# A change to a kernel

A Trainium2 kernel in raw Bass. Each change is traced through the code before it is run; then its result is given, and at the end why.

## The inputs

From the reference program:

~~~python
D_MODEL = 1024
BATCH = 1
SEQ = 512
DEPTH = 2
DEC_BATCH = 8
DEC_SEQ = 8
PAST_LEN = 256
PAGE_SIZE = 128
HEAD_DIM = 64
CONV_K = 4
RMS_EPS = 1e-6
MLP_HIDDEN = 4 * D_MODEL
QUERY_BLOCK = 128
N_AB = (DEPTH + 1) // 2
N_CD = DEPTH // 2
SSM_HEADS = D_MODEL // 64
SSM_HEAD_DIM = 64
SSM_INNER = SSM_HEADS * SSM_HEAD_DIM
SSM_GROUPS = 2
SSM_STATE = 128
SSM_CONV_DIM = SSM_INNER + 2 * SSM_GROUPS * SSM_STATE
SSM_CHUNK = 128
NSA_HEADS = D_MODEL // 64
NSA_KV_HEADS = 2
NSA_REP = NSA_HEADS // NSA_KV_HEADS
NSA_BLOCK = 64
NSA_TOPK = 16
NSA_WINDOW = 512
NSA_CMP_HIDDEN = 256
GDN_HEADS = D_MODEL // 128
GDN_HEAD_DIM = 128
GDN_WIDTH = GDN_HEADS * GDN_HEAD_DIM
GDN_CHUNK = 64
DIL_PATTERNS = ((128, 1), (512, 4), (2048, 16))
DIL_GROUPS = len(DIL_PATTERNS)
DIL_HEADS_PER_GROUP = 8
AB_IN = SSM_INNER + SSM_CONV_DIM + SSM_HEADS + NSA_HEADS * HEAD_DIM + 6 * NSA_KV_HEADS * HEAD_DIM + 3 * NSA_HEADS
AB_MIX = SSM_INNER + NSA_HEADS * HEAD_DIM
NEG = -1e30
~~~

The reference program's inputs, by name, type and shape:

~~~text
x_prompt: float32 [1, 512, 1024]
x_sample: float32 [8, 8, 1024]
cache_ssm_conv: float32 [1, 8, 3, 1536]
state_ssm: float32 [1, 8, 16, 64, 128]
cache_nsa_kv: float32 [1, 20, 128, 4, 2, 64]
cache_nsa_win_kv: float32 [1, 8, 256, 2, 2, 64]
cache_gdn_conv: float32 [1, 8, 3, 3072]
state_gdn: float32 [1, 8, 8, 128, 128]
cache_dil0_kv: float32 [1, 8, 128, 2, 8, 64]
cache_dil1_kv: float32 [1, 8, 256, 2, 8, 64]
cache_dil2_kv: float32 [1, 8, 256, 2, 8, 64]
page_table: int32 [8, 2]
norm_mix_pre: float32 [2, 1024]
norm_mix_post: float32 [2, 1024]
norm_mlp_pre: float32 [2, 1024]
norm_mlp_post: float32 [2, 1024]
mlp_w1: float32 [2, 1024, 4096]
mlp_w2: float32 [2, 4096, 1024]
ab_w_in: float32 [1, 1024, 4416]
ab_w_out: float32 [1, 2048, 1024]
ssm_conv_w: float32 [1, 4, 1536]
ssm_conv_b: float32 [1, 1536]
ssm_dt_bias: float32 [1, 16]
ssm_a_log: float32 [1, 16]
ssm_d: float32 [1, 16]
ssm_norm_w: float32 [1, 1024]
nsa_pe_k: float32 [1, 64, 64]
nsa_pe_v: float32 [1, 64, 64]
nsa_ck_w1: float32 [1, 4096, 256]
nsa_ck_w2: float32 [1, 256, 64]
nsa_cv_w1: float32 [1, 4096, 256]
nsa_cv_w2: float32 [1, 256, 64]
cd_w_in: float32 [1, 1024, 8720]
cd_w_out: float32 [1, 1536, 1024]
gdn_conv_w: float32 [1, 4, 3072]
gdn_dt_bias: float32 [1, 8]
gdn_a_log: float32 [1, 8]
gdn_norm_w: float32 [1, 128]
~~~

## The kernel

This version passes the check below. Parts that the changes do not touch are left out, as marked.

~~~python
from contextlib import ExitStack, contextmanager
import numpy as np
import concourse.bass as bass
from concourse import mybir
F32 = mybir.dt.float32
F32R = mybir.dt.float32r
I32 = mybir.dt.int32
ALU = mybir.AluOpType
ACT = mybir.ActivationFunctionType
AX = mybir.AxisListType
P = 128
D = 1024
KT = D // P
SEQ = 512
NB, NS = 8, 8
TS = NB * NS
NT = SEQ // P
TT = NT + 1
TOK = SEQ + TS
HALF = TOK // 2
TP = TT * P
# ... lines 22 to 63 left out
def stage(nc, *names):
    at = nc.next_id()
    sems = [nc.alloc_semaphore(f"{name}_{at}") for name in names]
    with nc.Block(no_gpsimd_drain=True) as block:
        yield (block, *sems)
    nc.clear_and_free_semaphores(sems)
    nc.all_engine_barrier()
def bc(ap, axis, n):
    u = ap.unsqueeze(axis)
    shape = list(u.shape)
    shape[axis] = n
    return u.to_broadcast(shape)
# ... lines 76 to 80 left out
def plan_chunks(K):
    plan = []
    K.at = {}
    def cols(w, c0, n, units):
# ... lines 85 to 146 left out
    K.chunks = plan
    K.end, K.split_at, K.split_chunks = [], [], []
    done = 0
    for n, (_, _, units, split, _) in enumerate(plan):
# ... lines 151 to 155 left out
    K.hi_sent = K.lo_sent = 0
# ... lines 157 to 160 left out
    K.high_slot, K.high_free, held = [], [], {}
    for i, n in enumerate(K.split_chunks):
        at = i % (HIGHS + 2) if n in wide else i % HIGHS
# ... lines 164 to 171 left out
    at = K.high_slot[i]
    return K.WH[:, at, 0:used] if at < HIGHS else K.WX[:, at - HIGHS, 0:used]
def fill_ring(K, sp, last):
    while K.issued <= min(last, len(K.chunks) - 1):
# ... lines 176 to 178 left out
        kt, cols, _, _, parts = K.chunks[n]
        W = slot(K.WR, n, RING, kt, cols)
# ... lines 181 to 183 left out
def chunk_wait(K, pe, n):
    kt, cols = K.chunks[n][:2]
    pe.wait_ge(K.w_landed[n % RING], landed(K, n))
    return slot(K.WR, n, RING, kt, cols)
def split_high(K, act, last):
    while K.hi_sent < len(K.split_chunks) and K.split_chunks[K.hi_sent] <= last:
        i = K.hi_sent
        n = K.split_chunks[i]
        used = K.chunks[n][0] * K.chunks[n][1]
# ... lines 193 to 197 left out
def split_low(K, pool, last):
    while K.lo_sent < len(K.split_chunks) and K.split_chunks[K.lo_sent] <= last:
        i = K.lo_sent
        n = K.split_chunks[i]
        used = K.chunks[n][0] * K.chunks[n][1]
# ... lines 203 to 206 left out
def split_wait(K, pe, n):
    kt, cols = K.chunks[n][:2]
# ... lines 209 to 213 left out
    act.activation(ss, ss, ACT.Ln, scale=1.0 / n, bias=K.eps[0:ss.shape[0], :]).then_inc(link, 1)
    act.wait_ge(link, 1)
    return act.activation(ss, ss, ACT.Exp, scale=-0.5)
def half_of(b):
    return slice(b * HALF, (b + 1) * HALF)
def first_norm(nc, K, HW):
    XS = K.YT[:, 0:KT, :].rearrange("p k n -> p (k n)").rearrange("p (t d) -> p t d", t=TT)
    table = K.table
    with ExitStack() as ctx:
        SQ = ctx.enter_context(nc.sbuf_tensor("fn_sq", [P, 2, TOK], F32))
        SS = ctx.enter_context(nc.sbuf_tensor("fn_ss", [P, TOK], F32))
        RS = ctx.enter_context(nc.sbuf_tensor("fn_rs", [P, TOK], F32))
# ... lines 226 to 232 left out
            def _(sp):
                sp.wait_ge(K.table_in, 16)
                for b in range(NB):
                    for n in range(PAGES):
                        page = sp.value_load(table[0:1, b * PAGES + n:b * PAGES + n + 1], min_val=0,
                                             max_val=K.n_phys - 1)
                        sp.dma_start(K.past[b, n * PAGE:(n + 1) * PAGE, :],
                                     K.nsa_kv[0].rearrange("n r k g d -> n r (k g d)")[bass.ds(page, 1), :, :]
                                     .rearrange("n r c -> (n r) c")).then_inc(K.past_in, 16)
# ... lines 242 to 308 left out
            def _(pool):
                pool.memset(K.HT[:, :, TOK:TP], 0.0).then_inc(padded, 1)
                pool.wait_ge(padded, 1)
                pool.tensor_copy(K.HH[:, :, TOK:TP], K.HT[:, :, TOK:TP]).then_inc(padded, 1)
                pool.wait_ge(padded, 2)
                pool.tensor_copy(K.HTr[:, :, TOK:TP], K.HT[:, :, TOK:TP]).then_inc(padded, 1)
                split_low(K, pool, 0)
# ... lines 316 to 322 left out
def proj_matmuls(K, pe, W, mode, at, pair):
# ... lines 324 to 331 left out
        rows, n = TILES[at][1], wh.shape[2]
# ... lines 333 to 336 left out
def project(nc, K, name, units, masks=None, sync=None):
# ... lines 338 to 341 left out
    first = K.end[units[0][0] - 1]
    with stage(nc, f"{name}_act", f"{name}_dve") as (block, act_done, dve_done):
        sem = {"act": act_done, "dve": dve_done}
        @block.sync
        def _(sp):
            if sync:
                sync(sp, act_done, dve_done, done_by)
            fill_ring(K, sp, units[-1][0] + RING)
        @block.gpsimd
        def _(pool):
            if masks:
                masks.draw(pool)
            split_low(K, pool, units[-1][0] + 1)
        @block.tensor
        def _(pe):
            for i, (chunk, mode, at, eng, _) in enumerate(units):
                if i == 0 or units[i - 1][0] != chunk:
                    W = split_wait(K, pe, chunk)
                if i >= 4:
                    e = units[i - 4][3]
                    pe.wait_ge(sem[e], done_by[e][i - 3])
                proj_matmuls(K, pe, W, mode, at, i % 4).then_inc(K.mm, 1)
# ... lines 364 to 371 left out
        def _(act):
            evacuate(act, "act")
        @block.vector
        def _(dve):
            if masks:
                masks.build(K, dve)
            evacuate(dve, "dve")
# ... lines 379 to 384 left out
def initialise(nc, K):
    with ExitStack() as ctx:
        def tmp(name, shape, dt=I32):
            return ctx.enter_context(nc.sbuf_tensor(name, shape, dt))
# ... lines 389 to 399 left out
            def _(sp):
                XS = K.YT[:, 0:KT, :].rearrange("p k n -> p (k n)").rearrange("p (t d) -> p t d", t=TT)
                sp.dma_start(XS[:, 0:NT, :], K.x_prompt[0].rearrange("(t p) d -> p t d", p=P)).then_inc(K.x_in, 16)
                sp.dma_start(XS[0:TS, NT, :], K.x_sample.rearrange("b s d -> (b s) d")).then_inc(K.x_in, 16)
                fill_ring(K, sp, RING - 1)
            @block.scalar
            def _(act):
                for i, w in enumerate((K.norm_mix_pre[0], K.norm_mlp_pre[0], K.norm_mix_pre[1], K.norm_mlp_pre[1],
                                       K.norm_mix_post[0], K.norm_mlp_post[0], K.norm_mix_post[1], K.norm_mlp_post[1])):
                    act.dma_start(K.norm_rows[i * KT:(i + 1) * KT, :], w.rearrange("(k p) -> k p", p=P)).then_inc(K.small_in, 16)
                load_conv_rows(act, K, K.conv_rows, K.ssm_conv[0], K.ssm_conv_w[0], K.ssm_conv_b[0], [(0, 0, SCONV)], K.small_in)
                act.dma_start(K.table[:], K.page_table.rearrange("b n -> (b n)").unsqueeze(0)).then_inc(K.table_in, 16)
            @block.gpsimd
            def _(pool):
                pool.memset(K.eps[:], EPS).then_inc(x_zero, 1)
                pool.memset(K.ones[:], 1.0).then_inc(x_zero, 1)
                pool.iota(diff[:], [[1, P]], base=1024, channel_multiplier=-1).then_inc(iota_done, 1)
                pool.iota(fi[:], [[1, P]], base=0, channel_multiplier=0).then_inc(iota_done, 1)
                pool.iota(pi[:], [[0, P]], base=0, channel_multiplier=1).then_inc(iota_done, 1)
                pool.iota(cb[:], [[P, NT], [-HD, NBLK]], base=1 - HD, channel_multiplier=1).then_inc(iota_done, 1)
                pool.iota(selc[:], [[1, TS]], base=0, channel_multiplier=0).then_inc(iota_done, 1)
                pool.iota(step[:], [[0, 1]], base=0, channel_multiplier=1).then_inc(iota_done, 1)
# ... lines 422 to 455 left out
class SampleMasks:
    def __init__(self, nc, ctx, rows, groups):
        self.rows, self.groups = rows, groups
        self.own, self.own2, self.own3 = (ctx.enter_context(nc.sbuf_tensor(f"i{rows}_own{i}", [P, 15, NS], I32)) for i in range(3))
        self.step = ctx.enter_context(nc.sbuf_tensor(f"i{rows}_row", [P, 1], I32))
        self.drawn, self.link = (ctx.enter_context(nc.semaphore(f"{n}{rows}")) for n in ("own_drawn", "own_link"))
# ... lines 462 to 489 left out
class LevelMasks:
    def __init__(self, nc, ctx):
        self.diff, self.xr, self.fi, self.pi, self.t1, self.t2, self.lo = (
            ctx.enter_context(nc.sbuf_tensor(f"l_{n}", [P, P], I32)) for n in ("diff", "xr", "fi", "pi", "t1", "t2", "lo"))
        self.drawn, self.link = (ctx.enter_context(nc.semaphore(n)) for n in ("level_drawn", "level_link"))
# ... lines 495 to 508 left out
class DilatedMasks:
    def __init__(self, nc, ctx):
        def tmp(name, shape):
            return ctx.enter_context(nc.sbuf_tensor(f"j_{name}", shape, I32))
# ... lines 513 to 517 left out
        self.drawn, self.link = (ctx.enter_context(nc.semaphore(n)) for n in ("dil_drawn", "dil_link"))
# ... lines 519 to 559 left out
def load_conv_rows(eng, K, rows, hist_dram, w_dram, b_dram, cols, sem):
    nh = NB * (CONVK - 1)
    for to, at, n in cols:
        eng.dma_start(rows[0:nh, to:to + n], hist_dram[:, :, at:at + n].rearrange("b s c -> (b s) c")).then_inc(sem, 16)
        eng.dma_start(rows[nh:nh + CONVK, to:to + n], w_dram[:, at:at + n]).then_inc(sem, 16)
    if b_dram is not None:
        eng.dma_start(rows[nh + CONVK:nh + CONVK + 1, :], b_dram.unsqueeze(0)).then_inc(sem, 16)
def turn_conv_rows(K, pe, rows, bank, n_ch, n):
# ... lines 568 to 574 stand in the diff
    XW = 2 * (PW + NB * SW)
    XC = work[:, 0:XW].rearrange("p (s n) -> p s n", s=2)
# ... lines 577 to 584 stand in the diff
        @block.gpsimd
        def _(pool):
            for j in range(2):
                pool.memset(XC[:, j, 0:CONVK - 1], 0.0).then_inc(zeroed, 1)
            pool.memset(SX[:, :, TOK:TP], 0.0).then_inc(zeroed, 1)
            split_low(K, pool, last_chunk + 1)
        @block.tensor
        def _(pe):
# ... lines 593 to 601 stand in the diff
        @block.scalar
        def _(act):
            for u in range(n_ch):
                if u % 2 == 0:
                    split_high(K, act, first + u // 2 + 1)
                act.wait_ge(K.mm, before + u + 1)
                if u >= 2:
# ... lines 609 to 621 stand in the diff
            dve.wait_ge(zeroed, 3)
            n = 0
            for u in range(n_ch):
                dve.wait_ge(raw_ready, 4 * (u + 1))
                s = XC[:, u % 2, PW:].rearrange("p (b s) -> p b s", b=NB)
                dve.tensor_copy(keep[:, u, 0:3], XC[:, u % 2, PW - 3:PW])
                dve.tensor_copy(keep[:, u, 3:27].rearrange("p (b s) -> p b s", b=NB), s[:, :, NS:]).then_inc(kept, 1)
                if u >= 2:
                    dve.wait_ge(silu_done, u - 1)
                op = CO[:, u % 2, 0:SEQ]
                os_ = CO[:, u % 2, SEQ:].rearrange("p (b s) -> p b s", b=NB)
                for i in range(CONVK):
                    w = wT[:, u, i:i + 1]
                    xp, xs = XC[:, u % 2, i:i + SEQ], s[:, :, i:i + NS]
                    if i == 0:
                        if bias:
# ... lines 638 to 651 left out
def turn_kept(K, pe, keep, n_ch):
    for c in range(n_ch):
        last = pe.transpose(K.PS[0:27, 5 + c // 4, (c % 4) * P:(c % 4 + 1) * P], keep[:, c, :], K.ident[:])
    return last
def store_conv_state(K, sp, rows, out_p, out_s, cols):
    for to, at, n in cols:
        sp.dma_start(out_p[0, :, at:at + n], rows[0:3, to:to + n]).then_inc(K.state_out, 16)
        sp.dma_start(out_s[:, :, at:at + n].rearrange("b s c -> (b s) c"), rows[3:27, to:to + n]).then_inc(K.state_out, 16)
    K.n_state_out += 2 * len(cols)
# ... lines 661 to 677 left out
def ssm(nc, K, HW):
    NCH = SCONV // P
    with ExitStack() as ctx:
        def sb(name, shape):
            return ctx.enter_context(nc.sbuf_tensor(name, shape, F32))
        SX = sb("s_SX", [P, NCH, TP])
# ... lines 684 to 692 left out
        with ExitStack() as c2:
            keep = c2.enter_context(nc.sbuf_tensor("s_keep", [P, NCH, 27], F32))
            DTT = c2.enter_context(nc.sbuf_tensor("s_DTT", [SH, TP], F32))
            cols = [(0, 0, SCONV)]
# ... lines 697 to 704 left out
                def _(sp):
                    fill_ring(K, sp, K.at["dt"] + RING)
                    sp.wait_ge(kept_out, 3)
                    store_conv_state(K, sp, rows, K.o_ssm_conv_p[0], K.o_ssm_conv_s[0], cols)
                    sp.wait_ge(K.state_out, 16 * K.n_state_out)
                @block.gpsimd
                def _(pool):
                    pool.memset(DTT[:, TOK:TP], 0.0).then_inc(padded, 1)
                    split_low(K, pool, K.at["dt"] + 1)
# ... lines 714 to 766 left out
def ssd_tiles(nc, K, SX, Y, dt, la, dlast, acs, eacs, rowp, h0a):
    with ExitStack() as ctx:
        def sb(name, shape):
            return ctx.enter_context(nc.sbuf_tensor(name, shape, F32))
# ... lines 771 to 779 left out
        used = SX[:, 0:8, :].rearrange("p c n -> p (c n)")
        h0 = [ap.rearrange("p (q n) -> p q n", n=P) for ap in
# ... lines 782 to 784 left out
        with ExitStack() as c2:
# ... lines 786 to 789 left out
            with stage(nc, "tr_done", "x_copied", "ul_ready", "yd_ready", "tok_ready", "cb_done", "cb_masked", "r_done", "r_read",
# ... lines 791 to 800 left out
                def _(sp):
                    for b in range(2):
                        sp.dma_start(h0[b], request_state(K.state_ssm, b)).then_inc(K.h0_in[0], 16)
                    sp.wait_ge(tr_done, TT)
                    sp.wait_ge(diag_done, NT)
                    for b in range(2, NB):
                        sp.dma_start(h0[b], request_state(K.state_ssm, b)).then_inc(K.h0_in[1], 16)
# ... lines 808 to 876 left out
                def _(pool):
                    def gates(t, hq):
# ... lines 879 to 1092 left out
            def _(sp):
                sp.wait_ge(h_new, 1)
                sp.dma_start(K.o_ssm_p[0, 0].rearrange("(q e) p n -> (e p) q n", e=2),
                             Hout.rearrange("p (q n) -> p q n", q=HP)).then_inc(K.state_out, 16)
                for i in range(NB // 2):
                    sp.wait_ge(s_read, GROUPS * (i + 1))
                    for b in (2 * i, 2 * i + 1):
                        sp.dma_start(request_state(K.o_ssm_s, b), h0[b]).then_inc(K.state_out, 16)
                K.n_state_out += NB + 1
def ssm_gate(nc, K, Y, chunk):
    with ExitStack() as ctx:
# ... lines 1104 to 1106 left out
        before = K.end[chunk - 1]
        with stage(nc, "z_silu", "z_used") as (block, z_silu, z_used):
            @block.sync
            def _(sp):
                fill_ring(K, sp, chunk + 3 + RING)
                sp.wait_ge(K.state_out, 16 * K.n_state_out)
            @block.gpsimd
            def _(pool):
                masks.draw(pool)
                split_low(K, pool, chunk + 4)
            @block.tensor
            def _(pe):
                for i, (c, t) in enumerate(units):
                    if t == 0:
                        W = split_wait(K, pe, chunk + c)
                    if i >= 4:
                        pe.wait_ge(z_silu, i - 3)
                    proj_matmuls(K, pe, W, "N", t, i % 4).then_inc(K.mm, 1)
            @block.scalar
            def _(act):
                for i, (c, t) in enumerate(units):
                    if t == 0:
                        split_high(K, act, chunk + c + 1)
                    n = TILES[t][1]
                    act.wait_ge(K.mm, before + i + 1)
                    if i >= 2:
                        act.wait_ge(z_used, i - 1)
                    act.activation(SZ[0:n, i % 2, :], K.PS[0:n, 2 * (i % 4), 0:QW], ACT.Silu).then_inc(z_silu, 1)
            @block.vector
            def _(dve):
                masks.build(K, dve)
                for i, (c, t) in enumerate(units):
                    n = TILES[t][1]
                    y = Y[0:n, t, c * QW:(c + 1) * QW]
                    dve.wait_ge(z_silu, i + 1)
                    dve.tensor_tensor(y, y, SZ[0:n, i % 2, :], ALU.mult).then_inc(z_used, 1)
def ssm_norm(nc, K, Y):
    with ExitStack() as ctx:
        SQ = ctx.enter_context(nc.sbuf_tensor("n_sq", [P, D], F32))
        ss = ctx.enter_context(nc.sbuf_tensor("n_ss", [P, TT], F32))
        nw = ctx.enter_context(nc.sbuf_tensor("n_w", [P, KT], F32))
# ... lines 1148 to 1150 left out
            def _(act):
                act.dma_start(nw[:], K.ssm_norm_w[0].rearrange("(k p) -> p k", p=P),
                              allow_slow_non_contiguous=True).then_inc(nw_in, 16)
                for t in range(TT):
                    if t:
                        act.wait_ge(sq_done, t)
                    act.activation(SQ[:], Y[:, t, :], ACT.Square, accum_out=ss[:, t:t + 1]).then_inc(sq_done, 1)
                inv_rms(act, K, ss[:], D, sq_done, TT, rs_link).then_inc(rs_done, 1)
# ... lines 1159 to 1258 left out
    work = K.HF[:].rearrange("p k n -> p (k n)")
# ... lines 1260 to 1263 left out
    S = work[:, 1024:1536].rearrange("p (t h n) -> p t h n", t=NT, h=NH)
# ... lines 1265 to 1272 left out
        def _(sp):
            fill_ring(K, sp, chunk + 7 + RING)
        @block.scalar
        def _(act):
            def hidden(kv):
                act.wait_ge(K.mm, K.end[chunk + 4 * kv + 3])
                act.activation(HSr[:, kv, :], K.PS[0:R, 2 + kv, 0:QW], ACT.Silu).then_inc(hid_silu, 1)
            hidden(0)
            act.wait_ge(s_ready, 1)
            act.activation(flat, flat, ACT.Exp, scale=SCALE).then_inc(exp_done, 1)
            hidden(1)
# ... lines 1284 to 1402 left out
    rows = K.HF[:].rearrange("p k n -> p (k n)")[:, 1024 * b:1024 * (b + 1)] if b < 5 else \
# ... lines 1404 to 1412 left out
    N = len(units)
# ... lines 1414 to 1583 left out
    cols = (slice(NK + SBLK, FULL), slice(0, NK))
# ... lines 1585 to 1602 left out
            def _(pool):
                split_low(K, pool, K.at["mix", 0] + 1)
# ... lines 1605 to 1751 left out
def chain_rms(K, act, C, b, n):
    rs = K.PS[:, C.bank + b, 0:HALF]
    act.wait_ge(C.ones, n)
    act.activation(rs, rs, ACT.Ln, scale=1.0 / D, bias=K.eps[:]).then_inc(C.link, 1)
    act.wait_ge(C.link, n)
    act.activation(rs, rs, ACT.Exp, scale=-0.5).then_inc(C.rs, 1)
def chain_rms_both(K, act, C):
    rs = [K.PS[:, C.bank + b, 0:HALF] for b in range(2)]
    for b in range(2):
        act.wait_ge(C.ones, 2 + b)
        act.activation(rs[b], rs[b], ACT.Ln, scale=1.0 / D, bias=K.eps[:]).then_inc(C.link, 1)
    act.wait_ge(C.link, 3)
    for b in range(2):
        act.activation(rs[b], rs[b], ACT.Exp, scale=-0.5).then_inc(C.rs, 1)
def chain_x(K, dve, C, b, ks, n=None):
# ... lines 1767 to 1809 left out
def half_product(K, pe, out, wh, wl, c, b, C=None):
# ... lines 1811 to 1833 left out
def layer_tail(nc, K, layer, parts):
# ... lines 1835 to 1838 left out
    before = K.end[mix - 1]
# ... lines 1840 to 1843 left out
    def up_at(r, j):
        first = K.end[up0 + 2 * order.index((True, r)) - 1]
# ... lines 1846 to 1848 left out
    with ExitStack() as ctx:
        def sb(name, shape, dt=F32):
# ... lines 1851 to 1854 left out
        K.WX = sb("WX", [P, 2, KT * CW], F32R)
        AH, ACC = high_low("AH", [P, NA, TOK])
        SQ1 = sb("SQ1", [P, 2, 2, HALF])
        K.SS1, K.SS2 = sb("SS1", [P, 2, HALF]), sb("SS2", [P, 2, HALF])
        K.SQ2 = sb("SQ2", [P, 4, HALF])
# ... lines 1860 to 1866 left out
        with stage(nc, "a_high", "a_low", "x_back", "relu_done", "sq_done", "high_done", "low_done", "acc_done", "z_out",
# ... lines 1868 to 1891 left out
            def _(pe):
# ... lines 1893 to 1905 left out
                for q in range(3):
                    for c in range(NC):
                        W = split_wait(K, pe, mix + q * NC + c)
# ... lines 1909 to 1917 left out
                for b in range(2):
                    for c in range(NC):
                        W = split_wait(K, pe, mix + 3 * NC + c)
# ... lines 1921 to 2237 left out
def gdn(nc, K):
    with ExitStack() as ctx:
        def sb(name, shape):
            return ctx.enter_context(nc.sbuf_tensor(name, shape, F32))
        C = Ctx()
        C.beta, C.gcum, C.dl, C.beg, C.g = (sb(f"g_{n}", [P, TT, GH]) for n in ("beta", "gc", "dl", "beg", "g"))
        C.nw = sb("g_nw", [P, 1])
        HW = sb("g_HW", [P, 2, 12, NB * (CONVK - 1) + CONVK])
        rows = K.X[:, 0:1536]
        gdn_scalars(nc, K, K.at["ba"], C, HW)
        high = K.YT[:, 8:16, :].rearrange("p k n -> p (k n)")
        HH = GH // 2
        for p in range(2):
            with ExitStack() as c2:
                SX = c2.enter_context(nc.sbuf_tensor(f"g_SX{p}", [P, 3 * HH, TP], F32))
# ... lines 2253 to 2260 stand in the diff
                    for q in range(HH // 2):
                        gdn_pair(nc, K, C, SX, (high[:, 0:8 * TP].rearrange("p (s n) -> p s n", s=8), big[:]), S, q, HH * p)
                gdn_norm(nc, K, C, SX, high, HH, HH * p)
def gdn_scalars(nc, K, chunk, C, HW):
    U = TT * GH
    with ExitStack() as ctx:
        def sb(name, shape):
            return ctx.enter_context(nc.sbuf_tensor(name, shape, F32))
# ... lines 2269 to 2271 left out
        BAT = sb("h_BAT", [2 * GH, TP])
        masks = LevelMasks(nc, ctx)
        rows = [K.X[:, 1536 * p:1536 * (p + 1)] for p in range(2)]
        n_rows = NB * (CONVK - 1) + CONVK
        gf, gcf, dlf, bef, betaf = (x[:].rearrange("p t h -> p (t h)") for x in (C.g, C.gcum, C.dl, C.beg, C.beta))
        with stage(nc, "rows_in", "conv_in", "conv_turned", "padded", "ba_out", "ba_turned", "exp_in", "exp_out", "g_ready", "cum_mm",
# ... lines 2278 to 2280 left out
            def _(sp):
                fill_ring(K, sp, chunk + RING)
                sp.wait_ge(K.x_in, 48)
                for p in range(2):
                    load_conv_rows(sp, K, rows[p], K.gdn_conv[0], K.gdn_conv_w[0], None, gdn_cols(p), conv_in)
            @block.gpsimd
            def _(pool):
                pool.memset(BAT[:, TOK:TP], 0.0).then_inc(padded, 1)
                masks.draw(pool)
                split_low(K, pool, chunk + 1)
# ... lines 2291 to 2328 left out
            def _(dve):
# ... lines 2330 to 2338 left out
                do(dve.tensor_tensor(C.g[:], C.g[:], bc(rowp[:, 0, :], 1, TT), ALU.mult))
                dve.tensor_scalar(gf, gf, -1.0, None, ALU.mult).then_inc(g_ready, 1)
                dve.wait_ge(conv_turned, 1)
                for p in range(2):
                    dve.tensor_copy(HW[:, p].rearrange("p c n -> p (c n)"), K.PS[:, 5 + p, 0:12 * n_rows])
                dve.wait_ge(cum_mm, 1)
                do(dve.tensor_copy(gcf, K.PS[:, 3, 0:U]))
# ... lines 2346 to 2412 stand in the diff
    last_pair = 2 * pair + 2 == GH // 2
    B = []
    for a in range(2):
        b = Ctx()
# ... lines 2417 to 2423 stand in the diff
        b.S = S[:, heads[a], :]
        b.S0 = K.X[:, 1536 + D * a:1536 + D * (a + 1)].rearrange("p (b n) -> p b n", b=NB)
        h = heads[a]
        b.q, b.k, b.v = SX[:, h, :], SX[:, 4 + h, :], SX[:, 8 + h, :]
        b.kdec, b.vb, b.w, b.qg, b.O = b.k, b.v, b.LT, b.DT, b.q
        b.h = h_base + h
        b.bank = 4 * a
        b.A = K.PSF[:, 2048 * a:2048 * a + TP]
        b.Bp = K.PSF[:, 2048 * a + 1024:2048 * a + 1024 + TP]
        B.append(b)
    def t5(ap):
        return ap.rearrange("p (t n) -> p t n", n=P)
    def tile_(ap, t):
        return ap[:, t * P:(t + 1) * P]
    KS = range(1, LEVELS)
    pe_steps = (["R", "BR", "kk", "qk", "ktok", "vtok", "turnT"]
                + [x for k in KS for x in ([("X", k), ("TX", k), ("TXT", k)] if k < LEVELS - 1 else [("X", k), ("TXT", k)])]
# ... lines 2441 to 2450 stand in the diff
            block, pe0, pe1, act0, act1, dve0, dve1, pool0, pool1, s0_in, dve_link):
        pes, acts, dves, pools = (pe0, pe1), (act0, act1), (dve0, dve1), (pool0, pool1)
        @block.sync
        def _(sp):
            if pair:
                sp.wait_ge(K.state_out, 16 * K.n_state_out)
            for b in B:
                sp.dma_start(b.S0, K.state_gdn[0, :, b.h].rearrange("b k v -> k b v")).then_inc(s0_in, 16)
            for a, b in enumerate(B):
                sp.wait_ge(dves[a], DV[("S", NT - 1)])
                sp.dma_start(K.o_gdn_p[0, 0, b.h], b.S).then_inc(K.state_out, 16)
            for a, b in enumerate(B):
                sp.wait_ge(dves[a], DV["S0"])
                sp.dma_start(K.o_gdn_s[0, :, b.h].rearrange("b k v -> k b v"), b.S0).then_inc(K.state_out, 16)
# ... lines 2465 to 2475 stand in the diff
                    pool.wait_ge(dves[a], DV["LT"])
                    if k > 1:
                        pool.wait_ge(pes[a], PE[("X", k - 1)])
                    pool.tensor_tensor(t5(b.AL), t5(b.LT), bc(K.LV[:, k, :], 1, TT), ALU.mult).then_inc(pools[a], 1)
            for a, b in enumerate(B):
                pool.wait_ge(dves[a], DV["QKD"])
                pool.tensor_tensor(b.qg, b.q, b.E, ALU.mult).then_inc(pools[a], 1)
# ... lines 2483 to 2490 stand in the diff
                act.wait_ge(dves[a], DV["DT"])
                act.activation(b.E, b.A, ACT.Exp).then_inc(acts[a], 1)
                act.activation(b.DT, b.DT, ACT.Exp).then_inc(acts[a], 1)
            for a, b in enumerate(B):
                act.wait_ge(pes[a], PE["vtok"])
                for t in range(TT):
                    last = act.mul(tile_(b.vb, t), tile_(b.Bp, t), C.beta[:, t, b.h:b.h + 1])
                last.then_inc(acts[a], 1)
            for a, b in enumerate(B):
                act.wait_ge(pes[a], PE["turnT"])
                act.copy(b.TM, b.A).then_inc(acts[a], 1)
            for k in KS:
                for a, b in enumerate(B):
                    n = TP if k < 3 else SEQ
                    act.wait_ge(pes[a], PE[("X", k)])
# ... lines 2506 to 2511 left out
            for t in range(NT):
                for a, b in enumerate(B):
                    act.wait_ge(pes[a], PE[("vn", t)])
                    act.copy(tile_(b.TM, t), tile_(b.A, t)).then_inc(acts[a], 1)
            o = 1536
            for a, b in enumerate(B):
                f = K.PSF[:, 2048 * a + o:2048 * a + o + 512]
                act.wait_ge(pes[a], PE["svn"])
                act.copy(b.TM[:, SEQ:TOK], f[:, 256 + TS:256 + 2 * TS]).then_inc(acts[a], 1)
            for a, b in enumerate(B):
                f = K.PSF[:, 2048 * a + o:2048 * a + o + 512]
                act.wait_ge(pes[a], PE["svt"])
                act.copy(b.VN4, K.PS[0:TS, b.bank + 1, 0:P]).then_inc(acts[a], 1)
            for a, b in enumerate(B):
                f = K.PSF[:, 2048 * a + o:2048 * a + o + 512]
                act.wait_ge(pes[a], PE["so"])
                act.wait_ge(pools[a], PO["qg"])
                act.copy(b.O[:, 0:SEQ], b.Bp[:, 0:SEQ])
                act.copy(b.O[:, SEQ:TOK], f[:, 256:256 + TS]).then_inc(acts[a], 1)
# ... lines 2531 to 2539 stand in the diff
                dve.tensor_tensor(t5(b.DT), t5(b.DT), K.NM5, ALU.add).then_inc(dves[a], 1)
            for a, b in enumerate(B):
                dve.wait_ge(acts[a], AC["DT"])
                dve.wait_ge(pes[a], PE["BR"])
                dve.tensor_tensor(b.LT, b.Bp, b.DT, ALU.mult).then_inc(dves[a], 1)
                dve.wait_ge(dves[a], DV["LT1"])
                dve.wait_ge(pes[a], PE["kk"])
                dve.tensor_tensor(b.LT, b.LT, b.A, ALU.mult).then_inc(dves[a], 1)
            for a, b in enumerate(B):
                dve.wait_ge(pes[a], PE["qk"])
                dve.tensor_tensor(b.QKD, b.Bp, b.DT, ALU.mult).then_inc(dves[a], 1)
            for a, b in enumerate(B):
                dve.wait_ge(pools[a], PO["L0"])
                dve.tensor_tensor(t5(b.TT), bc(K.ident[:], 1, TT), t5(b.TT), ALU.subtract).then_inc(dves[a], 1)
# ... lines 2554 to 2581 left out
            for a, b in enumerate(B):
                dve.wait_ge(pes[a], PE["ss"])
                dve.tensor_tensor(b.S0, b.S0, K.PSF[:, 2048 * a:2048 * a + NB * P].rearrange("p (b n) -> p b n", b=NB),
                                  ALU.add).then_inc(dves[a], 1)
        @block.tensor
        def _(pe):
            def wide(a, out, lhs, rhs):
                pe.matmul(out[:, 0:SEQ], lhs, rhs[:, 0:SEQ], start=True, stop=True)
                return pe.matmul(out[:, SEQ:TP], lhs, rhs[:, SEQ:TP], start=True, stop=True)
            def tiles(out, lhs, rhs, n=TT):
                for t in range(n):
                    last = pe.matmul(tile_(out, t), tile_(lhs, t), tile_(rhs, t), start=True, stop=True)
                return last
            def turn(out, src):
                for t in range(TT):
# ... lines 2597 to 2607 stand in the diff
                tiles(b.A, b.k, b.k).then_inc(pes[a], 1)
            for a, b in enumerate(B):
                pe.wait_ge(dves[a], DV["LT1"])
                tiles(b.Bp, b.k, b.q).then_inc(pes[a], 1)
            for a, b in enumerate(B):
                pe.wait_ge(dves[a], DV["LT"])
                turn(b.A, b.k).then_inc(pes[a], 1)
                pe.wait_ge(dves[a], DV["QKD"])
                turn(b.Bp, b.v).then_inc(pes[a], 1)
            for a, b in enumerate(B):
                pe.wait_ge(dves[a], DV["tok"])
                turn(b.A, b.TT).then_inc(pes[a], 1)
            for k in KS:
# ... lines 2621 to 2683 left out
def dilated(nc, K):
    HP = DH // 2
    with ExitStack() as ctx:
        def sb(name, shape):
            return ctx.enter_context(nc.sbuf_tensor(name, shape, F32))
        K.MS = sb("MS", [P, OLD])
        K.HM = sb("HM", [P, 2])
# ... lines 2691 to 2702 left out
        KST = spare[:, 0:2 * DW].rearrange("p (s n) -> p s n", s=2)
# ... lines 2704 to 2713 left out
def dilated_keys(nc, K, chunk, KD, KST):
    units = [(c, t) for c in range(2 * DG) for t in range(TT)]
    before = K.end[chunk - 1]
    KS = KST.rearrange("p s (e n) -> p (s e) n", e=2)
    with stage(nc, "k_rows", "turned", "k_copied") as (block, k_rows, turned, k_copied):
# ... lines 2719 to 2730 left out
        def _(sp):
            for i, (c, t) in enumerate(units):
                if t == 0:
                    fill_ring(K, sp, chunk + c - 1 + RING)
                sp.wait_ge(k_rows, i + 1)
                for dst, p0, n in stores[i]:
                    sp.dma_start(dst, KS[p0:p0 + n, i % 4, :]).then_inc(K.keys_out[i % 4], 16)
                    K.n_keys_out[i % 4] += 1
            fill_ring(K, sp, chunk + 2 * DG - 1 + RING)
        @block.gpsimd
        def _(pool):
            split_low(K, pool, chunk + 2 * DG)
        @block.tensor
        def _(pe):
# ... lines 2745 to 2752 left out
            for i, (c, t) in enumerate(units):
                if t == 0:
                    W = split_wait(K, pe, chunk + c)
# ... lines 2756 to 2775 left out
        def _(dve):
            for i, (c, t) in enumerate(units):
                n = TILES[t][1]
                dve.wait_ge(turned, i + 1)
                dve.tensor_copy(KD[:, 2 * c:2 * c + 2, t * P:t * P + n],
                                K.PS[:, 6 + i % 2, 0:QW].rearrange("p (h n) -> p h n", h=2)[:, :, 0:n]).then_inc(k_copied, 1)
def dilated_prompt_heads(nc, K, q_tiles, KD, V, spare):
    HP = DH // 2
    units = [(hp, i) for hp in range(HP) for i in range(NT)]
    N = len(units)
    work = K.HT[:].rearrange("p k n -> p (k n)")
# ... lines 2787 to 2790 left out
    with ExitStack() as ctx:
        nm = ctx.enter_context(nc.sbuf_tensor("f_nm", [P, 3, 2], F32))
        sm = ctx.enter_context(nc.sbuf_tensor("f_sm", [P, 3, 2], F32))
# ... lines 2794 to 2932 left out
def dilated_sample(nc, K, q_tiles, KD, V, spare):
# ... lines 2934 to 2942 left out
    with ExitStack() as ctx:
        mx = ctx.enter_context(nc.sbuf_tensor("v_mx", [P, 2], F32))
        sm = ctx.enter_context(nc.sbuf_tensor("v_sm", [P, 2], F32))
# ... lines 2946 to 3110 left out
def build(nc, K, upto=99):
    with ExitStack() as ctx:
        def sb(name, shape, dt=F32):
# ... lines 3114 to 3116 left out
        K.n_phys = K.nsa_kv.shape[1]
        K.PS = ctx.enter_context(nc.psum_tensor("PS", [P, 8, 512], F32))
        K.PSF = K.PS[:].rearrange("p b n -> p (b n)")
# ... lines 3120 to 3122 left out
        K.X = sb("X", [P, KT * TP])
        K.XT = K.X[:].rearrange("p (k n) -> p k n", k=KT)
        K.HF, K.HH = sb2("HH", [P, KT, TP])
        K.HT, K.HTr = sb2("HT", [P, KT, TP])
        K.YT, K.YTr = sb2("YT", [P, 16, TP])
        K.WR, K.WRr = sb2("WR", [P, RING, KT * CW])
        K.WH = sb("WH", [P, HIGHS, KT * CW], F32R)
        K.eps = sb("eps", [P, 1])
        K.normT = sb("normT", [P, 8, KT])
        K.ident, K.ones, K.B8, K.CM = (sb(n, [P, P]) for n in ("ident", "ones", "B8", "CM"))
        UN = sb("UN", [P, 2 * TT * P])
        K.U5, K.NM5 = (UN[:, i * TT * P:(i + 1) * TT * P].rearrange("p (t n) -> p t n", t=TT) for i in range(2))
        K.MJ = UN[:]
        K.CV, K.CN = sb("CV", [P, NT, NBLK]), sb("CN", [P, NT, NBLK])
        K.R8, K.SELH = sb("R8", [8, P]), sb("SELH", [P, NH])
        K.SELC, K.SELT = sb("SELC", [P, NB, TS]), sb("SELT", [P, NB])
        K.MO = sb("MO", [P, 3, 15, NS])
        K.w_landed = [sem(f"w_landed{i}") for i in range(RING)]
        K.x_in, K.small_in, K.past_in, K.kept, K.state_out, K.weights_in = (
            sem(n) for n in ("x_in", "small_in", "past_in", "kept", "state_out", "weights_in"))
        K.n_weights_in = 0
        K.mm, K.hi, K.lo = (sem(n) for n in ("mm", "hi", "lo"))
        K.keys_out = [sem(f"keys_out{i}") for i in range(4)]
        K.request_in = sem("request_in")
        K.h0_in = [sem(f"h0_in{i}") for i in range(2)]
        K.rows_in, K.mlp_in, K.gates_in = sem("rows_in"), sem("nsa_mlp_in"), sem("gates_in")
        K.old_keys, K.old_values = ([sem(f"old_{n}{i}") for i in range(3)] for n in ("keys", "values"))
        K.n_state_out, K.n_keys_out = 0, [0] * 4
        K.issued = 0
        plan_chunks(K)
        K.x_mid = nc.dram_tensor("x_mid", (P, KT, TOK), F32).ap()
        K.table = sb("table", [1, NB * PAGES], I32)
        K.table_in = sem("table_in")
        YTF = K.YT[:].rearrange("p k n -> p (k n)")
        K.conv_rows, K.norm_rows = YTF[:, KT * TP:KT * TP + SCONV], YTF[0:8 * KT, KT * TP + SCONV:KT * TP + SCONV + P]
# ... lines 3158 to 3171 left out
            def _(sp):
                sp.wait_ge(K.kept, 64)
                sp.wait_ge(K.past_in, 16 * NB * PAGES)
                sp.wait_ge(K.state_out, 16 * K.n_state_out)
                for i in range(4):
                    sp.wait_ge(K.keys_out[i], 16 * K.n_keys_out[i])
                for n in range(K.issued - RING, K.issued):
                    sp.wait_ge(K.w_landed[n % RING], landed(K, n))
# ... lines 3180 to 3203 left out
    for name, shape in _OUTS:
        o[name] = nc.dram_tensor(f"out_{name}", shape, F32, kind="ExternalOutput").ap()
    K = Ctx()
# ... lines 3207 to 3210 left out
     K.gdn_dt_bias, K.gdn_a_log, K.gdn_norm_w) = (i[n] for n in _INS)
    K.dil = (d0, d1, d2)
# ... lines 3213 to 3215 left out
    K.o_dil_p, K.o_dil_s = (p0, p1, p2), (s0, s1, s2)
    K.past = nc.dram_tensor("past_rows", (NB, PAST, 4 * 2 * HD), F32).ap()
    K.gate_rows = nc.dram_tensor("gate_rows", (TS, 3 * NH), F32).ap()
# ... lines 3219 to 3221 left out
~~~

## The check

Each version is built for the chip and then run in the instruction-level simulator with its race detector on. The run must end, and the outputs must be finite and agree with the reference within bounds. A version can fail by a data race, a semaphore race, a deadlock, NaN or inf, wrong values, a read of memory that it has not written, or a refusal by the build. The simulator fills memory that was never written with NaN and refuses most reads of bytes that still belong to an earlier tile.

## Change 1, to the kernel above

~~~diff
--- before.py
+++ after.py
@@ -568,7 +568,7 @@
     for c in range(n_ch):
         last = pe.transpose(K.PS[:, bank, c * n:(c + 1) * n], rows[0:n, c * P:(c + 1) * P], K.ident[0:n, 0:n])
     return last
-def project_conv(nc, K, name, first, n_ch, HW, bias, SX, keep, work):
+def project_conv(nc, K, name, first, n_ch, HW, bias, SX, keep, work, RS=None):
     NHIST = NB * (CONVK - 1)
     wT = HW[:, :, NHIST:]
     PW, SW = CONVK - 1 + SEQ, CONVK - 1 + NS
@@ -577,8 +577,10 @@
     CO = work[:, XW:XW + 2 * TOK].rearrange("p (s n) -> p s n", s=2)
     before = K.end[first - 1] if first else 0
     last_chunk = first + n_ch // 2 - 1
+    n_sums, pairs = (0, 4) if RS is None else (RS.shape[1], 3)
     with stage(nc, f"{name}_raw", f"{name}_kept", f"{name}_tap", f"{name}_conv",
-               f"{name}_silu", f"{name}_zero") as (block, raw_ready, kept, tap, conv_done, silu_done, zeroed):
+               f"{name}_silu", f"{name}_zero", f"{name}_squared", f"{name}_summed", f"{name}_kept_sum") as (
+            block, raw_ready, kept, tap, conv_done, silu_done, zeroed, squared, summed, sum_kept):
         @block.sync
         def _(sp):
             fill_ring(K, sp, last_chunk + RING)
@@ -593,9 +595,16 @@
             for u in range(n_ch):
                 if u % 2 == 0:
                     W = split_wait(K, pe, first + u // 2)
-                if u >= 4:
-                    pe.wait_ge(raw_ready, 4 * (u - 3))
-                proj_matmuls(K, pe, W, "T", u % 2, u % 4).then_inc(K.mm, 1)
+                if u >= pairs:
+                    pe.wait_ge(raw_ready, 4 * (u - pairs + 1))
+                proj_matmuls(K, pe, W, "T", u % 2, u % pairs).then_inc(K.mm, 1)
+                if 0 <= u - 3 < n_sums:
+                    i = u - 3
+                    pe.wait_ge(squared, i + 1)
+                    if i:
+                        pe.wait_ge(sum_kept, i)
+                    pe.matmul(K.PS[:, 6, :], K.ones[:], RS[:, i, 0:SEQ], start=True, stop=True)
+                    pe.matmul(K.PS[:, 7, 0:TS], K.ones[:], RS[:, i, SEQ:TOK], start=True, stop=True).then_inc(summed, 1)
         def silu(act, u):
             act.wait_ge(conv_done, u + 1)
             act.activation(SX[:, u, 0:TOK], CO[:, u % 2, :], ACT.Silu).then_inc(silu_done, 1)
@@ -609,13 +618,20 @@
                     act.wait_ge(conv_done, u - 1)
                     act.wait_ge(kept, u - 1)
                 s = XC[:, u % 2, PW:].rearrange("p (b s) -> p b s", b=NB)
-                b = 2 * (u % 4)
+                b = 2 * (u % pairs)
                 act.copy(XC[:, u % 2, CONVK - 1:CONVK - 1 + HALF], K.PS[:, b, 0:HALF]).then_inc(raw_ready, 1)
                 act.copy(XC[:, u % 2, CONVK - 1 + HALF:PW], K.PS[:, b + 1, 0:SEQ - HALF]).then_inc(raw_ready, 1)
                 act.copy(s[:, :, CONVK - 1:], K.PS[:, b + 1, SEQ - HALF:HALF].rearrange("p (b s) -> p b s", b=NB)).then_inc(raw_ready, 1)
                 act.copy(s[:, :, 0:CONVK - 1], HW[:, u, 0:NHIST].rearrange("p (b s) -> p b s", b=NB)).then_inc(raw_ready, 1)
                 if u >= 1:
                     silu(act, u - 1)
+                if 0 <= u - 1 < n_sums:
+                    act.wait_ge(silu_done, u)
+                    act.activation(RS[:, u - 1, :], SX[:, u - 1, 0:TOK], ACT.Square).then_inc(squared, 1)
+                if 0 <= u - 4 < n_sums:
+                    act.wait_ge(summed, u - 3)
+                    act.copy(RS[:, u - 4, 0:SEQ], K.PS[:, 6, :])
+                    act.copy(RS[:, u - 4, SEQ:TOK], K.PS[:, 7, 0:TS]).then_inc(sum_kept, 1)
             silu(act, n_ch - 1)
         @block.vector
         def _(dve):
@@ -2253,8 +2269,9 @@
                 cols = gdn_cols(p)
                 with ExitStack() as c3:
                     keep = c3.enter_context(nc.sbuf_tensor(f"g_keep{p}", [P, 12, 27], F32))
-                    project_conv(nc, K, f"gconv{p}", K.at["gconv"] + 6 * p, 12, HW[:, p], False, SX, keep, high)
-                    gdn_l2norm(nc, K, SX, high, 2 * HH, HH, (keep, rows, cols))
+                    RS = c3.enter_context(nc.sbuf_tensor(f"g_RS{p}", [P, 2 * HH, TOK], F32))
+                    project_conv(nc, K, f"gconv{p}", K.at["gconv"] + 6 * p, 12, HW[:, p], False, SX, keep, high, RS)
+                    gdn_l2norm(nc, K, SX, RS, HH, keep, rows, cols, C, gates_and_betas(high), HH * p)
                 with ExitStack() as c3:
                     big = c3.enter_context(nc.sbuf_tensor(f"k_big{p}", [P, 8, TP], F32))
                     S = c3.enter_context(nc.sbuf_tensor(f"k_S{p}", [P, HH, P], F32))
@@ -2346,67 +2363,75 @@
                 dve.tensor_tensor(dlf, K.PS[:, 4, 0:U], gcf, ALU.subtract).then_inc(cum_out, 1)
                 dve.wait_ge(exp_out, 5)
                 dve.tensor_tensor(bef, betaf, eg[:], ALU.mult)
-def norm_over_partitions(nc, K, tiles, high, scale, apply, conv=None):
-    N = len(tiles)
-    RS = high[:, 0:N * TOK].rearrange("p (s n) -> p s n", s=N)
-    with stage(nc, "squared", "summed", "logged", "rs_ready", "used", "kept_turned", "kept_out") as (
-            block, squared, summed, logged, rs_ready, used, kept_turned, kept_out):
-        if conv:
-            keep, rows, cols = conv
-            @block.sync
-            def _(sp):
-                sp.wait_ge(kept_out, 3)
-                store_conv_state(K, sp, rows, K.o_gdn_conv_p[0], K.o_gdn_conv_s[0], cols)
-        else:
-            @block.sync
-            def _(sp):
-                sp.wait_ge(K.state_out, 16 * K.n_state_out)
+def gates_and_betas(high):
+    return [(high[:, (7 - 7 * a) * TP:(8 - 7 * a) * TP], high[:, (5 - 4 * a) * TP:(6 - 4 * a) * TP]) for a in range(2)]
+def gdn_l2norm(nc, K, SX, RS, n_q, keep, rows, cols, C, first, h0):
+    N = RS.shape[1]
+    with stage(nc, "logged", "rs_ready", "used", "kept_turned", "kept_out") as (
+            block, logged, rs_ready, used, kept_turned, kept_out):
+        @block.sync
+        def _(sp):
+            sp.wait_ge(kept_out, 3)
+            store_conv_state(K, sp, rows, K.o_gdn_conv_p[0], K.o_gdn_conv_s[0], cols)
         @block.tensor
         def _(pe):
-            if conv:
-                turn_kept(K, pe, keep, 12).then_inc(kept_turned, 1)
-            for i in range(N):
-                pe.wait_ge(squared, i + 1)
-                if i == 4:
-                    pe.wait_ge(logged, 2)
-                c = i % 4
-                pe.matmul(K.PS[:, c, :], K.ones[:], RS[:, i, 0:SEQ], start=True, stop=True)
-                pe.matmul(K.PS[:, 4, c * TS:(c + 1) * TS], K.ones[:], RS[:, i, SEQ:TOK], start=True, stop=True).then_inc(summed, 1)
+            turn_kept(K, pe, keep, 12).then_inc(kept_turned, 1)
+        @block.gpsimd
+        def _(pool):
+            for a, (gates, betas) in enumerate(first):
+                g, b = (ap.rearrange("p (t n) -> p t n", n=P) for ap in (gates, betas))
+                pool.tensor_tensor(g, K.U5, bc(C.g[:, :, h0 + a], 2, P), ALU.mult)
+                pool.tensor_tensor(b, bc(K.ident[:], 1, TT), bc(C.beta[:, :, h0 + a], 2, P), ALU.mult)
         @block.scalar
         def _(act):
-            for b in range(0, N, 4):
-                for i in range(b, b + 4):
-                    act.activation(RS[:, i, :], tiles[i], ACT.Square).then_inc(squared, 1)
-                act.wait_ge(summed, b + 4)
-                act.activation(RS[:, b:b + 4, 0:SEQ], K.PS[:, 0:4, :], ACT.Ln, scale=scale, bias=K.eps[:]).then_inc(logged, 1)
-                act.activation(RS[:, b:b + 4, SEQ:TOK], K.PS[:, 4, 0:4 * TS].rearrange("p (s n) -> p s n", s=4), ACT.Ln,
-                               scale=scale, bias=K.eps[:]).then_inc(logged, 1)
             for i in range(0, N, 2):
-                act.wait_ge(logged, 2 * (i // 4 + 1))
+                act.activation(RS[:, i:i + 2, :], RS[:, i:i + 2, :], ACT.Ln, scale=1.0, bias=K.eps[:]).then_inc(logged, 1)
+            for i in range(0, N, 2):
+                act.wait_ge(logged, i // 2 + 1)
                 act.activation(RS[:, i:i + 2, :], RS[:, i:i + 2, :], ACT.Exp, scale=-0.5).then_inc(rs_ready, 1)
         @block.vector
         def _(dve):
-            if conv:
-                dve.wait_ge(kept_turned, 1)
-                for i in range(3):
-                    dve.tensor_copy(rows[0:27, 512 * i:512 * (i + 1)], K.PS[0:27, 5 + i, :]).then_inc(kept_out, 1)
+            dve.wait_ge(kept_turned, 1)
+            for i in range(3):
+                dve.tensor_copy(rows[0:27, 512 * i:512 * (i + 1)], K.PS[0:27, 5 + i, :]).then_inc(kept_out, 1)
             for i in range(N):
+                x = SX[:, i, 0:TOK]
                 dve.wait_ge(rs_ready, i // 2 + 1)
-                apply(dve, i, RS[:, i, :]).then_inc(used, 1)
-def gdn_l2norm(nc, K, SX, high, n, n_q, conv):
-    tiles = [SX[:, i, 0:TOK] for i in range(n)]
-    norm_over_partitions(nc, K, tiles, high, 1.0, lambda dve, i, rs: dve.scalar_tensor_tensor(
-        tiles[i], tiles[i], P ** -0.5 if i < n_q else 1.0, rs, ALU.mult, ALU.mult), conv)
-def gdn_norm(nc, K, C, SX, high, n, h0):
-    tiles = [SX[:, i, 0:TOK] for i in range(n)]
-    with ExitStack() as ctx:
-        link = ctx.enter_context(nc.semaphore(f"norm_link{h0}"))
-        def apply(dve, i, rs):
-            dve.tensor_tensor(tiles[i], tiles[i], rs, ALU.mult).then_inc(link, 1)
-            dve.wait_ge(link, i + 1)
-            y = K.YT[:, h0 + i, 0:TOK]
-            return dve.scalar_tensor_tensor(y, tiles[i], C.nw[:, 0:1], y, ALU.mult, ALU.mult)
-        norm_over_partitions(nc, K, tiles, high, 1.0 / P, apply)
+                dve.scalar_tensor_tensor(x, x, P ** -0.5 if i < n_q else 1.0, RS[:, i, :], ALU.mult, ALU.mult).then_inc(used, 1)
+def gdn_norm(nc, K, C, SX, high, N, h0):
+    tiles = [SX[:, i, 0:TOK] for i in range(N)]
+    ys = [K.YT[:, h0 + i, 0:TOK] for i in range(N)]
+    RS = high[:, 0:N * TOK].rearrange("p (s n) -> p s n", s=N)
+    with stage(nc, "squared", "summed", "logged", "rs_ready", "gated", "used") as (
+            block, squared, summed, logged, rs_ready, gated, used):
+        @block.sync
+        def _(sp):
+            sp.wait_ge(K.state_out, 16 * K.n_state_out)
+        @block.tensor
+        def _(pe):
+            for i in range(N):
+                pe.wait_ge(squared, i + 1)
+                pe.matmul(K.PS[:, i, :], K.ones[:], RS[:, i, 0:SEQ], start=True, stop=True)
+                pe.matmul(K.PS[:, 4, i * TS:(i + 1) * TS], K.ones[:], RS[:, i, SEQ:TOK], start=True, stop=True).then_inc(summed, 1)
+        @block.scalar
+        def _(act):
+            for i in range(N):
+                act.activation(RS[:, i, :], tiles[i], ACT.Square).then_inc(squared, 1)
+            act.wait_ge(summed, N)
+            act.activation(RS[:, :, 0:SEQ], K.PS[:, 0:N, :], ACT.Ln, scale=1.0 / P, bias=K.eps[:])
+            act.activation(RS[:, :, SEQ:TOK], K.PS[:, 4, 0:N * TS].rearrange("p (s n) -> p s n", s=N), ACT.Ln,
+                           scale=1.0 / P, bias=K.eps[:]).then_inc(logged, 1)
+            act.wait_ge(logged, 1)
+            for i in range(N):
+                act.activation(RS[:, i, :], RS[:, i, :], ACT.Exp, scale=-0.5).then_inc(rs_ready, 1)
+        @block.vector
+        def _(dve):
+            for i in range(N):
+                dve.scalar_tensor_tensor(ys[i], tiles[i], C.nw[:, 0:1], ys[i], ALU.mult, ALU.mult).then_inc(gated, 1)
+            for i in range(N):
+                dve.wait_ge(gated, i + 1)
+                dve.wait_ge(rs_ready, i + 1)
+                dve.tensor_tensor(ys[i], ys[i], RS[:, i, :], ALU.mult).then_inc(used, 1)
 LEVELS = 7
 def gdn_pair(nc, K, C, SX, bigs, S, pair, h_base):
     heads = (2 * pair, 2 * pair + 1)
@@ -2417,7 +2442,7 @@
         b.big = big = bigs[a]
         tiles = [big[:, i, :] for i in range(8)]
         b.XS, b.AL, b.TM, b.E, b.DT, b.LT, b.QKD, b.TT = tiles
-        b.UG, b.IB = b.TT, b.LT
+        b.UG, b.IB = (b.TT, b.LT) if pair else gates_and_betas(bigs[0].rearrange("p s n -> p (s n)"))[a]
         b.VNm = big[0:TS, 0:2, :].rearrange("p s n -> p (s n)")[:, 0:NB * P].rearrange("p (b n) -> p b n", b=NB)
         b.VN4 = big[0:TS, 0:2, :].rearrange("p s n -> p (s n)")[:, NB * P:(NB + 1) * P]
         b.kbg = K.X[:, 3584 + TP * a:3584 + TP * (a + 1)]
@@ -2441,10 +2466,10 @@
                 + ["w"] + [x for t in range(NT) for x in (("vn", t), ("s", t))] + ["svn", "svt", "so", "ss"])
     act_steps = (["E", "DT", "vb", "TM"] + [("XS", k) for k in KS] + ["w"] + [("VN", t) for t in range(NT)]
                  + ["VT", "VN4", "O"])
-    dve_steps = (([] if pair else ["IB"]) + ["DT", "LT1", "LT", "QKD", "TT0", "tok"]
+    dve_steps = (["DT", "LT1", "LT", "QKD", "TT0", "tok"]
                  + [x for k in KS for x in ([("TM", k), ("TT", k)] if k < LEVELS - 1 else [("TT", k)])]
                  + [("S", t) for t in range(NT)] + ["VNm", "S0"])
-    pool_steps = ([] if pair else ["UG"]) + ["L0"] + [("AL", k) for k in KS] + ["qg"]
+    pool_steps = ["L0"] + [("AL", k) for k in KS] + ["qg"]
     at = [{s: i + 1 for i, s in enumerate(steps)} for steps in (pe_steps, act_steps, dve_steps, pool_steps)]
     PE, AC, DV, PO = at
     with stage(nc, "pe_0", "pe_1", "act_0", "act_1", "dve_0", "dve_1", "pool_0", "pool_1", "s0_in", "dve_link") as (
@@ -2465,11 +2490,9 @@
             K.n_state_out += 4
         @block.gpsimd
         def _(pool):
-            if pair == 0:
-                for a, b in enumerate(B):
-                    pool.tensor_tensor(t5(b.UG), K.U5, bc(C.g[:, :, b.h], 2, P), ALU.mult).then_inc(pools[a], 1)
             for a, b in enumerate(B):
                 pool.wait_ge(dves[a], DV["LT"])
+                pool.wait_ge(pes[1], PE["BR"])
                 pool.tensor_tensor(t5(b.TT), t5(b.LT), bc(K.LV[:, 0, :], 1, TT), ALU.mult).then_inc(pools[a], 1)
             for k in KS:
                 for a, b in enumerate(B):
@@ -2483,8 +2506,8 @@
             if not last_pair:
                 for a, b in enumerate(B):
                     pool.wait_ge(pes[a], PE["svn"])
-                    pool.tensor_tensor(t5(b.UG), K.U5, bc(C.g[:, :, b.h + 2], 2, P), ALU.mult)
-                    pool.tensor_tensor(t5(b.IB), bc(K.ident[:], 1, TT), bc(C.beta[:, :, b.h + 2], 2, P), ALU.mult)
+                    pool.tensor_tensor(t5(b.TT), K.U5, bc(C.g[:, :, b.h + 2], 2, P), ALU.mult)
+                    pool.tensor_tensor(t5(b.LT), bc(K.ident[:], 1, TT), bc(C.beta[:, :, b.h + 2], 2, P), ALU.mult)
         @block.scalar
         def _(act):
             for a, b in enumerate(B):
@@ -2531,9 +2554,6 @@
         @block.vector
         def _(dve):
             do = Chain(dve, dve_link)
-            if pair == 0:
-                for a, b in enumerate(B):
-                    dve.tensor_tensor(t5(b.IB), bc(K.ident[:], 1, TT), bc(C.beta[:, :, b.h], 2, P), ALU.mult).then_inc(dves[a], 1)
             for a, b in enumerate(B):
                 dve.wait_ge(pes[a], PE["R"])
                 do(dve.tensor_tensor(t5(b.DT), t5(b.A), bc(C.gcum[:, :, b.h], 2, P), ALU.subtract))
@@ -2597,11 +2617,7 @@
                     last = pe.transpose(tile_(out, t), tile_(src, t), K.ident[:])
                 return last
             for a, b in enumerate(B):
-                if pair == 0:
-                    pe.wait_ge(pools[a], PO["UG"])
                 wide(a, b.A, K.ones[:], b.UG).then_inc(pes[a], 1)
-                if pair == 0:
-                    pe.wait_ge(dves[a], DV["IB"])
                 wide(a, b.Bp, K.ones[:], b.IB).then_inc(pes[a], 1)
             for a, b in enumerate(B):
                 pe.wait_ge(acts[a], AC["E"])
~~~

### Trace

1. Hunks in order.
 - `project_conv` gains `RS`, `n_sums, pairs` and the semaphores `squared`, `summed`, `sum_kept`.
 - Its PE loop cycles over `pairs` bank pairs and adds two ones-matmuls into PSUM banks 6 and 7.
 - Its ACT loop reads bank `2 * (u % pairs)`, squares SX into RS, and copies the sums back into RS.
 - `gdn` allocates `g_RS{p}` and passes it on.
 - `norm_over_partitions` goes. `gdn_l2norm` and `gdn_norm` become separate stages, and Pool now writes gates and betas into `high`.
 - `gdn_pair` takes UG and IB for pair 0 from `high`, drops the UG and IB steps and their waits, and adds `pool.wait_ge(pes[1], PE["BR"])`.

2. Projection banks. HH = 4, so RS has 8 slots, `n_sums` = 8 and `pairs` = 3. Unit u uses banks 2(u%3) and the next one, at most 5. At u=3 PE reuses banks 0 and 1 after `raw_ready` reaches 4, which is unit 0's four ACT copies. At u=4 it waits 8, and at u=11 it waits 36, the end of unit 8, whose banks 4 and 5 it takes. The ACT bank index uses the same modulus. With RS None the values 0 and 4 give the old waits, and all three `n_sums` conditions are empty. Banks 6 and 7 are free of projection output.

3. Could the sum handshake block? PE sends projection u, then waits for `squared` at i+1 with i=u-3.
 - u=3: `squared` 1 comes from ACT iteration 1, which needs only projection 1 and `conv_done` 1.
 - u=4: PE waits `sum_kept` 1. ACT iteration 4 needs the mm count of projection 4, already issued, and `summed` 1 from PE iteration 3.
 - u=7: PE waits `squared` 5 (ACT iteration 5) and `sum_kept` 4 (ACT iteration 7, needing `summed` 4 from PE iteration 6).
 - u=10: i=7 needs `squared` 8 (ACT 8) and `sum_kept` 7 (ACT 10). The last sum is read at ACT u=11 with `summed` 8.
 All eight slots are summed and copied. `K.mm` gains nothing from the sums, so the planned ends hold. The bodies of `split_high` and its slot waits are left out; at ACT iteration u it asks for chunk u/2+1, while PE has already issued every unit through u before its possible stop. The printed lines show no cycle.

4. Data order on the sums. Square reads `SX[:, u - 1]` after `silu_done` reaches u, exactly silu(u-1) completed. PE reads RS after `squared`. The ACT copy over RS[i] follows `summed` i+1, carried by the second matmul; the Trainium skill's TensorE page says matmuls complete in program order, so the first has also read its half. The next bank-6 write waits for `sum_kept`, on the second of two ACT copies; ACT is strict FIFO. Each output is at most 512 fp32 in one bank, and each is a complete start-and-stop group. No two engines meet in banks 6 or 7.

5. Space. RS takes 8·576·4 = 18432 bytes, plus keep 12·27·4 = 1296, total 19728. The later context in the same place takes 20480 + 2048 = 22528 bytes. The first context stays below the second, so the peak of these two does not grow.

6. `gdn_l2norm`. RS holds finite sums in columns 0 to 575, written in the previous stage before its barrier. Four Ln instructions each take two slots, raising `logged` to 4; each Exp waits for its own Ln, at counts 1 to 4. DVE waits `rs_ready` i//2+1, 4 for i=7. Each of SX tiles 0 to 7 is scaled once, with P^-0.5 for i<4. Banks 5 to 7 carry the turned keep rows, read after `kept_turned`.

7. Pool in that stage writes `high` tiles 7 and 5 for head 0, and 0 and 1 for head 1. Does another user of `high` overlap? The conv work area (2358 floats) belonged to the previous stage, and RS no longer lies there. Operands are all SBUF, which GpSimd may use. `C.g` and `C.beta` come from `gdn_scalars`, and h0+a equals `b.h` for pair 0. The writes carry no increment; `stage` ends in `nc.all_engine_barrier()` before PE reads them in `gdn_pair`. That call stands after the semaphore clear, so the removed `PO["UG"]` and `DV["IB"]` waits are replaced by the stage boundary.

8. Borrowed tiles in pair 0. Head 1's gates lie in head 0's XS, and its betas in head 0's AL. Which writes may come before PE's head 1 BR?
 - AL: Pool reaches it only after the L0 loop, which waits `pes[1]` at BR, and BR follows R on PE.
 - XS: ACT waits X(1), issued on PE after both heads' R and BR and completed in that order.
 - Head 0 LT: DVE waits `pes[0]` at BR before overwriting its betas.
 - Head 0 TT: Pool waits `DV["LT"]`, later than BR.
 - E, DT, TM and QKD are tiles 3, 4, 2 and 6, outside the four borrowed.
 VNm also lies in tiles 0 and 1 but comes near the end. The borrowed tiles are safe.

9. Step counts. DVE's first increment is now DT for every pair and Pool's is L0; both lists lost exactly the removed increment. PE needs nothing before R and BR, so Pool's new wait cannot close a cycle. For pair 1, UG and IB are TT and LT again, and Pool fills `b.TT` and `b.LT` at the end of pair 0, where that pair's own UG and IB names no longer point for head 1. In pair 0, head 1's own TT and LT are first written whole by L0 and LT1, before any read.

10. `gdn_norm`. Four sums use banks 0 to 3, and 64-column slices of bank 4. ACT reads only after `summed` 4. The one `logged` increment sits on the second Ln, and FIFO order covers the first. Exp i gives `rs_ready` i+1. DVE forms tile·nw·y with `gated` i+1, then multiplies by RS after both waits, the same product reordered. ACT and DVE only read the SX tiles together. `ys` reach row 7 and `high` starts at row 8. The scale 1/P stays in both Ln calls.

11. Weighing. No printed line leaves a conflict, a lost increment or an unwritten read. Residual doubt lies in the unseen split-slot waits and in possible other callers of the removed helper. The riskiest new access is head 1's gates and betas in head 0's XS and AL, closed for AL by `pool.wait_ge(pes[1], PE["BR"])` and for XS by the X(1) wait. The forecast is a pass.

Verdict before the run: it passes the check (chance of passing: 88 in 100).

### Result

The version passed the check. It also gave the right result on a Trainium2 chip.

## Why change 1 passed

A near version failed with a data race:

~~~text
RaceCondition: Single-core race (core 0)
WRITE(YT) without proper synchronization with prior op WRITE(YT) which is Pool instruction #294, but this WRITE is only synchronized with Pool instructions through #290.
Prior Instruction I-16007 :  PL TensorTensor out=[dt.float32@YT_set+5760:[[10240, 128], [1, 640]]] in=[dt.float32@ident_set:[[128, 128], [0, 5], [1, 128]], dt.float32@g_beta_set+3:[[40, 128], [8, 5], [0, 128]]] op=AluOpType.mult 
Current Instruction I-16091 : ACT TensorCopy wait:S[pe_0_15942]>=35 out=[dt.float32@YT_set+6144:[[10240, 64], [1, 128]]] in=[dt.float32@PS_set+512:[[4096, 64], [1, 128]]]  update:S[act_0_15942]++1
~~~

From that version to this one:

~~~diff
--- before.py
+++ after.py
@@ -2507,6 +2507,6 @@
                 for a, b in enumerate(B):
                     pool.wait_ge(pes[a], PE["svn"])
-                    pool.tensor_tensor(t5(b.UG), K.U5, bc(C.g[:, :, b.h + 2], 2, P), ALU.mult)
-                    pool.tensor_tensor(t5(b.IB), bc(K.ident[:], 1, TT), bc(C.beta[:, :, b.h + 2], 2, P), ALU.mult)
+                    pool.tensor_tensor(t5(b.TT), K.U5, bc(C.g[:, :, b.h + 2], 2, P), ALU.mult)
+                    pool.tensor_tensor(t5(b.LT), bc(K.ident[:], 1, TT), bc(C.beta[:, :, b.h + 2], 2, P), ALU.mult)
         @block.scalar
         def _(act):
~~~

In pair 0, head 1's `b.UG` and `b.IB` are the borrowed tiles 0 and 1 of head 0's `big`, which are head 0's XS and AL. For head 0 the borrowed tiles 7 and 5 are its own TT and LT, so only head 1 is exposed.

The easiest place to break is Pool's refill for pair 1. The near version wrote it through `t5(b.UG)` and `t5(b.IB)`. Its message names the Pool multiply with `g_beta_set+3`, so head 1 of the pair, going to YT+5760. `high` starts at 8·640 = 5120, so that is tile 1. The ACT copy goes to 5120 + 1024 = 6144, which is head 0's `b.VN4` inside that tile. It waits for `pe_0` at 35, "svt". Pool had waited for both heads only as far as "svn", the step before, and ACT waited for Pool only through #290, not #294. Nothing ordered the two writes.

This version writes `t5(b.TT)` and `t5(b.LT)`, head 1's own tiles, which are also where pair 1 reads UG and IB. The early reads of the borrowed tiles are protected by `pool.wait_ge(pes[1], PE["BR"])` for AL and by ACT's wait on `("X", k)` for XS. The deciding rule, that overlapping writes on two engines need proper synchronization, such as a semaphore wait or an all-engine barrier between them, rests on the message, which reports the two writes as "without proper synchronization".

The trace in hindsight. The forecast was right. Step 9 decided the point that the near version breaks: Pool fills `b.TT` and `b.LT`, because "UG and IB names no longer point for head 1" at the tiles pair 1 reads. It did not work out that the old names would also collide with head 0's VN4, although step 8 placed VNm in tiles 0 and 1. Step 8 correctly closed the borrowed reads. Recounted: waits 36 at u=11, 19728 and 22528 bytes, 2358 floats. Step 3 rested on the left-out body of `split_high`, and step 11 left other callers of the removed helper open; the pass, in the simulator and on the chip, settles both for this kernel and its inputs.

To carry over. When a change lets one head's operand names point into another head's tiles for the first pair only, check every later write through those names, such as a refill for the next pair, against the owner's late uses of those bytes and against where the next pair will read.
